# A change to a kernel

A Trainium2 kernel in Tile. Each change is traced through the code before it is run; then its result is given, and at the end why.

## The inputs

From the reference program:

~~~python
D_MODEL = 1024
BATCH = 1
SEQ = 256
DEPTH = 2
N_MIXERS = 2
N_LAYERS_A = (DEPTH + 1) // 2
N_LAYERS_B = DEPTH // 2
D_FF = 2752
FFN_HALF = 0.5
ROPE_THETA = 500000.0
ROT_FRAC = 4
Q_BLOCK = 128
EPS = 1e-6
N_MOD = 9
A_HEADS = 16
A_HEAD_DIM = 64
A_KV_DIM = 64
IDX_HEADS = 8
IDX_DIM = 64
TOPK_MAX = 256
A_Q = A_HEADS * A_HEAD_DIM
A_IN = A_Q + 2 * A_KV_DIM + IDX_HEADS * IDX_DIM + IDX_DIM + IDX_HEADS
B_HEADS = 8
B_HEAD_DIM = 64
B_V_DIM = 2 * B_HEAD_DIM
B_QK = 2 * B_HEADS * B_HEAD_DIM
B_IN = 2 * B_QK + B_HEADS * B_V_DIM
kernel_name = "hybrid_dsa_diffattn_macaron_adaln"
_drawn_inputs = setup_inputs
def setup_inputs(seed: int = 0) -> dict:
    key = jax.random.key(seed)
    ks = jax.random.split(key, 18)
    f32 = jnp.float32
    def nrm(k, shape, fan_in, scale=1.0):
        return jax.random.normal(k, shape, f32) * (scale * fan_in ** -0.5)
    x = jax.random.normal(ks[0], (BATCH, SEQ, D_MODEL), f32)
    c = jax.random.normal(ks[1], (BATCH, D_MODEL), f32)
    offsets = jax.random.randint(ks[2], (BATCH, 1), 0, 1024, dtype=jnp.int32)
    positions = offsets + jnp.arange(SEQ, dtype=jnp.int32)[None, :]
    return {
        "x": x,
        "c": c,
        "positions": positions,
        "ada_w": nrm(ks[3], (DEPTH, D_MODEL, N_MOD * D_MODEL), D_MODEL, 0.5),
        "ada_b": 0.02 * jax.random.normal(ks[4], (DEPTH, N_MOD * D_MODEL), f32),
        "pre_norm": 1.0 + 0.05 * jax.random.normal(ks[5], (DEPTH, 3, D_MODEL), f32),
        "post_norm": 1.0 + 0.05 * jax.random.normal(ks[6], (DEPTH, 3, D_MODEL), f32),
        "ffn_w_gate": nrm(ks[7], (DEPTH, 2, D_MODEL, D_FF), D_MODEL),
        "ffn_w_up": nrm(ks[8], (DEPTH, 2, D_MODEL, D_FF), D_MODEL),
        "ffn_w_down": nrm(ks[9], (DEPTH, 2, D_FF, D_MODEL), D_FF),
        "dsa_w_in": nrm(ks[10], (N_LAYERS_A, D_MODEL, A_IN), D_MODEL),
        "dsa_w_out": nrm(ks[11], (N_LAYERS_A, A_HEADS * A_KV_DIM, D_MODEL), A_HEADS * A_KV_DIM),
        "diff_w_in": nrm(ks[12], (N_LAYERS_B, D_MODEL, B_IN), D_MODEL),
        "diff_w_out": nrm(ks[13], (N_LAYERS_B, B_HEADS * B_V_DIM, D_MODEL), B_HEADS * B_V_DIM),
        "diff_lambda": 0.1 * jax.random.normal(ks[14], (N_LAYERS_B, 4, B_HEAD_DIM), f32),
        "diff_subln": 1.0 + 0.05 * jax.random.normal(ks[15], (N_LAYERS_B, B_V_DIM), f32),
    }
def setup_inputs(seed=0):
    import zlib
    import numpy as np
    out = dict(_drawn_inputs(seed))
    spreads = {}
    factors = {}
    for name, (base, spread) in spreads.items():
        noise = np.random.default_rng([zlib.crc32(name.encode()), seed]).standard_normal(out[name].shape)
        drawn = base * np.exp(spread * noise) if base else spread * noise
        out[name] = __import__('jax').numpy.asarray(drawn.astype(out[name].dtype))
    for name, factor in factors.items():
        out[name] = (out[name] * factor).astype(out[name].dtype)
    return out
~~~

## The kernel

This version passes the check below. Parts that the changes do not touch are left out, as marked.

~~~python
import math
from contextlib import ExitStack
import concourse.bass as bass
import concourse.tile as tile
from concourse import mybir
from concourse._compat import with_exitstack
F32 = mybir.dt.float32
F32R = mybir.dt.float32r
I32 = mybir.dt.int32
AF = mybir.ActivationFunctionType
OP = mybir.AluOpType
AX = mybir.AxisListType
PSUM = bass.MemoryType.PSUM
D = 1024
DFF = 2752
EPS = 1e-6
EPS_COL = 0.032
INV_FREQ = [500000.0 ** (-i / 16.0) for i in range(0, 16, 2)]
NEG = -1e30
LAM_INIT = 0.8 - 0.6 * math.exp(-0.3 * 1)
HALF = 480
JOINT = [[960, 512], [1472, 512], [1984, 512], [2496, 256]]
LAG = 5
WBUFS = 7
RAWBUFS = 5
URGENT = 300
LAGX = 2
LAGN = 3
FDEL = [1, 3]
SETUP = [54, 60]
APRI = 0
TPRI = [200, 200]
BGSTART = [29, 2, 0, 0, 0, 4]
BGEND = [2, 2, 6, 5, 6, 0]
PEJ = [3, 2, 2, 3]
PIECES = [(i * 256, 256) for i in range(4)]
BIGBUFS = 11
MODBUFS = 5
BGCUM = [20, 24, 40, 55, 60, 64]
def bcast_rows(ap, n):
    return bass.AP(tensor=ap.tensor, offset=ap.offset, ap=[[0, 128], [1, n]])
@with_exitstack
def trunk(ctx, tc, x, c, positions, ada_w, ada_b, pre_norm, post_norm, ffn_w_gate, ffn_w_up,
          ffn_w_down, dsa_w_in, dsa_w_out, diff_w_in, diff_w_out, diff_lambda, diff_subln, out):
    nc = tc.nc
    consts = ctx.enter_context(tc.tile_pool(name="consts", bufs=1))
    wpool = ctx.enter_context(tc.tile_pool(name="wpool", bufs=WBUFS))
    rawp = ctx.enter_context(tc.tile_pool(name="rawp", bufs=RAWBUFS))
    actp = ctx.enter_context(tc.tile_pool(name="actp", bufs=1))
    tmpp = ctx.enter_context(tc.tile_pool(name="tmpp", bufs=4))
    small = ctx.enter_context(tc.tile_pool(name="small", bufs=2))
    psum = ctx.enter_context(tc.tile_pool(name="psum", bufs=1, space=PSUM))
    def urgent():
        return tc.high_priority(offset=URGENT)
    def tmp(name, shape=(128, 1024), dt=F32):
        return tmpp.tile(list(shape), dt, name=name, tag="tmp")
    def big(name, shape, dt=F32):
        return actp.tile(list(shape), dt, name=name, tag="big", bufs=BIGBUFS)
    def acc_tile(name):
        return psum.tile([128, 2, 512], F32, name=name, tag="acc", bufs=2)
    def tr_tile(name):
        return psum.tile([128, 4, 128], F32, name=name, tag="tr", bufs=2)
    def s_tile(name):
        return psum.tile([128, 4, 128], F32, name=name, tag="sc", bufs=2)
    def half(hf):
        return slice(hf * 512, (hf + 1) * 512)
    def flat(t):
        return t.rearrange("p a b -> p (a b)")
    HT = consts.tile([128, 2, 2, 8, 128], F32R, name="HT")
    crow = consts.tile([128, 8], F32, name="crow")
    nc.sync.dma_start(crow, c.rearrange("o (p j) -> (o p) j", j=8))
    X = []
    for t in range(2):
        xt = consts.tile([128, D + 2], F32, name=f"x{t}")
        nc.vector.memset(xt[:, D:D + 2], EPS_COL)
        X.append(xt)
    epsc = consts.tile([128, 1], F32, name="epsc")
    nc.vector.memset(epsc, EPS)
    jp = tmp("jp", (128, 128), I32)
    nc.gpsimd.iota(jp, pattern=[[1, 128]], base=0, channel_multiplier=-1)
    ident = consts.tile([128, 128], F32, name="ident")
    nc.vector.tensor_scalar(ident, jp, 0.0, None, op0=OP.is_equal)
    negc = consts.tile([128, 256], F32, name="negc")
    nc.vector.memset(negc[:, 0:128], 0.0)
    nc.vector.tensor_scalar(negc[:, 128:256], jp, 0.0, -NEG, op0=OP.is_gt, op1=OP.mult)
    ones = consts.tile([128, 128], F32, name="ones")
    nc.vector.memset(ones, 1.0)
    onesr = consts.tile([128, 128], F32R, name="onesr")
    nc.vector.tensor_copy(onesr, ones)
    mhalf = consts.tile([128, 8], F32, name="mhalf")
    nc.vector.memset(mhalf, -0.5)
    scond = consts.tile([128, 8], F32, name="scond")
    nc.scalar.activation(scond, crow, AF.Silu)
    cos2 = consts.tile([128, 2, 16], F32, name="cos2")
    sin2 = consts.tile([128, 2, 16], F32, name="sin2")
    lamneg = consts.tile([128, 1], F32, name="lamneg")
    sublnc = consts.tile([128, 1], F32, name="sublnc")
    def setup_rope():
        pi = small.tile([128, 2], I32, name="pi", bufs=1)
        nc.sync.dma_start(pi, positions.rearrange("o (t p) -> p (o t)", p=128))
        pf = small.tile([128, 2], F32, name="pf", bufs=1)
        nc.vector.tensor_copy(pf, pi)
        invf = small.tile([128, 8], F32, name="invf", bufs=1)
        for i in range(8):
            nc.vector.memset(invf[:, i:i + 1], INV_FREQ[i])
        ang = small.tile([128, 2, 8], F32, name="ang", bufs=1)
        for t in range(2):
            nc.vector.tensor_scalar(ang[:, t, :], invf, pf[:, t:t + 1], None, op0=OP.mult)
        kk = small.tile([128, 2, 8], F32, name="kk", bufs=1)
        magic = 12582912.0
        nc.vector.tensor_scalar(kk, ang, 1.0 / (2 * math.pi), magic, op0=OP.mult, op1=OP.add)
        nc.vector.tensor_scalar(kk, kk, magic, None, op0=OP.subtract)
        c1 = 6.28125
        c2 = math.floor((2 * math.pi - c1) * 2 ** 19) / 2 ** 19
        c3 = 2 * math.pi - c1 - c2
        for cc in (c1, c2, c3):
            nc.vector.scalar_tensor_tensor(ang, kk, -cc, ang, op0=OP.mult, op1=OP.add)
        nc.vector.tensor_scalar(ang, ang, math.pi, -math.pi, op0=OP.min, op1=OP.max)
        an = small.tile([128, 2, 8], F32, name="an", bufs=1)
# ... lines 120 to 126 left out
    def setup_diff():
        lb = small.tile([128, 4, 64], F32, name="lb", bufs=1)
        nc.sync.dma_start(lb.rearrange("p a b -> p (a b)"), bcast_rows(diff_lambda, 256))
        pr = small.tile([128, 2, 64], F32, name="lpr", bufs=1)
        nc.vector.tensor_tensor(pr, lb[:, 0:4:2, :], lb[:, 1:4:2, :], op=OP.mult)
        sm = small.tile([128, 2], F32, name="lsm", bufs=1)
        nc.vector.tensor_reduce(sm, pr, AX.X, OP.add)
        nc.scalar.activation(sm, sm, AF.Exp)
        nc.vector.tensor_tensor(lamneg, sm[:, 1:2], sm[:, 0:1], op=OP.subtract)
        nc.vector.tensor_scalar(lamneg, lamneg, -LAM_INIT, None, op0=OP.add)
        nc.sync.dma_start(sublnc, diff_subln.rearrange("o d -> d o"))
        nc.vector.tensor_scalar(sublnc, sublnc, 1.0 - LAM_INIT, None, op0=OP.mult)
    blocks = []
    block_of = []
    def add_matrix(w, k_tot, c0, n, r0=0):
        for k0 in range(0, k_tot, 256):
            rows = min(256, k_tot - k0)
            for j in range((rows + 127) // 128):
                block_of.append((len(blocks), j))
            blocks.append((w, r0 + k0, rows, c0, n, False))
    def add_joint(w, c0, n):
        rows = 128 * 1024 // n
        for k0 in range(0, D, rows):
            block_of.append((len(blocks), 0))
            blocks.append((w, k0, rows, c0, n, True))
    def add_ffn(l, s):
        gate, up, down = ffn_w_gate[l, s], ffn_w_up[l, s], ffn_w_down[l, s]
        if (l, s) == (0, 0):
            for k0 in range(0, D, 256):
                b = len(blocks)
                block_of.extend([(b, 0), (b + 1, 0), (b, 1), (b + 1, 1)])
                blocks.append((gate, k0, 256, 0, 2 * HALF, False))
                blocks.append((up, k0, 256, 0, HALF, False))
            add_matrix(up, D, HALF, HALF)
        else:
            add_matrix(gate, D, 0, 2 * HALF)
            add_matrix(up, D, 0, 2 * HALF)
        for c0, n in JOINT:
            add_joint(gate, c0, n)
            add_joint(up, c0, n)
        add_matrix(down, 2 * HALF, 0, D)
        add_matrix(down, DFF - 2 * HALF, 0, D, r0=2 * HALF)
# ... lines 169 to 179 left out
    W = {}
    def halves_of(raw, hl):
        nc.scalar.copy(hl[0], raw)
        nc.vector.tensor_tensor(hl[1], raw, hl[0].bitcast(F32), op=OP.subtract)
    def make_block(b):
        w, k0, rows, c0, n, joint = blocks[b]
        src = w[k0:k0 + rows, c0:c0 + n]
        if joint:
            raw = rawp.tile([128, rows // 128, n], F32, name="raw", tag="raw")
            nc.sync.dma_start(raw, src.rearrange("(j p) n -> p j n", p=128))
            hl = wpool.tile([128, 2, rows // 128, n], F32R, name="wj", tag="whl")
            halves_of(raw, (hl[:, 0], hl[:, 1]))
            return [hl]
        raw = rawp.tile([128, 2, 1024], F32, name="raw", tag="raw")
        full = rows // 128
        rest = rows - full * 128
        nc.sync.dma_start(raw[:, 0:full, 0:n], src[0:full * 128].rearrange("(j p) n -> p j n", p=128))
        if rest:
            for p in (0, 64):
                nc.sync.dma_start(raw[p:p + 64, full, 0:n], src[full * 128:rows])
        made = []
        for j in range(full + (1 if rest else 0)):
            r = 128 if j < full else rest
            hl = wpool.tile([128, 2, 1024], F32R, name="whl", tag="whl")
            nc.scalar.copy(hl[:, 0, 0:n], raw[:, j, 0:n])
            nc.vector.tensor_tensor(hl[0:r, 1, 0:n], raw[0:r, j, 0:n], hl[0:r, 0, 0:n].bitcast(F32), op=OP.subtract)
            made.append(hl)
        return made
    def weight(i):
        b, j = block_of[i]
        if b not in W:
            W[b] = make_block(b)
        return W[b][j]
    pos = [0, 0]
    def mm(t, acc, a_hl, k, halves, first, last, rows=128):
        w = weight(pos[t])
        pos[t] += 1
        hi = a_hl[0:rows, 0, k, :]
        lo = a_hl[:, 1, k, :]
        seq = []
        if rows == 128:
            steps = ((hi, 0, 128), (hi, 1, 128), (lo, 0, 128))
        else:
            steps = ((a_hl[:, 0, k, :], 0, 128), (hi, 1, rows))
        for lhs, part, r in steps:
            c0 = 0
            for hf, n in enumerate(halves):
                seq.append((hf, lhs, w[0:r, part, c0:c0 + n], n))
                c0 += n
        if last:
            seq.sort(key=lambda m: m[0])
        seen = set()
        for i, (hf, lhs, rhs, n) in enumerate(seq):
            nc.tensor.matmul(acc[:, hf, 0:n], lhs, rhs, start=(first and hf not in seen),
                             stop=(last and i % 3 == 2))
            seen.add(hf)
    def mm_joint(acc, k0, n, first, last):
        w = weight(pos[0])
        pos[0] += 1
        pos[1] += 1
        kt = 1024 // n
        nb = n // 128
        a = acc.rearrange("p a (b m) -> p (a b) m", m=256)
        for j in range(kt):
            for b in range(nb):
                for i, (wp, hp) in enumerate(((0, 0), (0, 1), (1, 0))):
                    nc.tensor.matmul(a[:, b, :], w[:, wp, j, b * 128:(b + 1) * 128], HT[:, :, hp, k0 + j, :],
                                     start=(first and j == 0 and i == 0 and b % 2 == 0),
                                     stop=(last and j == kt - 1 and i == 2), skip_group_check=True)
    MOD = {}
    def mod_tile(n, name):
        MOD.setdefault(n, {})[name] = t = consts.tile([128, D], F32, name=name, tag="mod", bufs=MODBUFS)
        return t
    def ada_items(n, part):
        l, s = divmod(n, 3)
        c0 = (3 * s + part) * D
        box = {}
        def begin():
            box["a"] = a = mod_tile(n, ("sh", "g", "pg")[part])
            nc.gpsimd.memset(a, 0.0)
            nc.sync.dma_start(a[0:1, :], ada_b[l:l + 1, c0:c0 + 1024])
        def go(i):
            raw = rawp.tile([128, 2, 1024], F32, name="araw", tag="raw")
            nc.sync.dma_start(raw, ada_w[l, :, c0:c0 + 1024].rearrange("(p j) n -> p j n", j=8)[:, 2 * i:2 * i + 2, :])
            a = box["a"]
            with tc.high_priority(offset=APRI):
                for j in range(2):
                    nc.vector.scalar_tensor_tensor(a, raw[:, j, :], scond[:, 2 * i + j:2 * i + j + 1], a,
                                                   op0=OP.mult, op1=OP.add)
        def end():
            a = box["a"]
            hl = rawp.tile([128, 2, 1024], F32R, name="ahl", tag="raw")
            if part:
                pb = tmp("pnb")
                nc.sync.dma_start(pb, bcast_rows((post_norm if part == 2 else pre_norm)[l, s], D))
            nc.scalar.copy(hl[:, 0, :], a)
            nc.vector.tensor_tensor(hl[:, 1, :], a, hl[:, 0, :].bitcast(F32), op=OP.subtract)
            m = a
            for hf in range(2):
                sl = half(hf)
                ps = tr_tile("ps_m")
                nc.tensor.matmul(flat(ps), onesr, hl[:, 0, sl], start=True, stop=False)
                nc.tensor.matmul(flat(ps), onesr, hl[:, 1, sl], start=False, stop=True)
                if part == 0:
                    nc.scalar.copy(m[:, sl], flat(ps))
                elif part == 1:
                    nc.vector.scalar_tensor_tensor(m[:, sl], flat(ps), 1.0, pb[:, sl], op0=OP.add, op1=OP.mult)
                else:
                    nc.vector.scalar_tensor_tensor(m[:, sl], flat(ps), 1.0 if s == 1 else 0.5, pb[:, sl],
                                                   op0=OP.mult, op1=OP.mult)
        def item(i):
            if i == 0:
                begin()
            go(i)
            if i == 3:
                end()
# ... lines 296 to 317 left out
        ps = flat(tr_tile("ps_mod0"))[:, 0:2 * n]
# ... lines 319 to 330 left out
        nc.tensor.matmul(ps, ones, flat(a), start=False, stop=True)
        nc.vector.scalar_tensor_tensor(m["g"][:, c], ps[:, n:2 * n], 1.0, pn, op0=OP.add, op1=OP.mult)
        nc.scalar.copy(m["sh"][:, c], ps[:, 0:n])
    def rstd_of(ss, n, name):
        r = small.tile([128, 8], F32, name=name, tag="rstd", bufs=4)
        nc.vector.tensor_scalar(r[:, 0:n], ss, EPS, None, op0=OP.add)
        nc.gpsimd.tensor_tensor(r[:, 0:n], r[:, 0:n], mhalf[:, 0:n], op=OP.pow)
        return r
    def split(dst, part, src, rows=128):
        nc.scalar.copy(dst[0:rows, 0, part, :], src)
        nc.vector.tensor_tensor(dst[0:rows, 1, part, :], src, dst[0:rows, 0, part, :].bitcast(F32),
                                op=OP.subtract)
    def normed(t):
        xt = X[t]
        ss = small.tile([128, 2], F32, name="ss", tag="ss", bufs=4)
        r = small.tile([128, 1], F32, name="rstd", tag="rstd1", bufs=4)
        for hf, w in enumerate((512, 513)):
            junk = tmp("junk", (128, 513))
            nc.scalar.activation(junk[:, 0:w], xt[:, hf * 512:hf * 512 + w], AF.Square, scale=1.0 / 32,
                                 accum_out=ss[:, hf:hf + 1])
        nc.scalar.activation(r, ss[:, 0:1], AF.Identity, bias=ss[:, 1:2])
        nc.gpsimd.tensor_tensor(r, r, mhalf[:, 0:1], op=OP.pow)
        return r, HT[:, t]
    def modulated(n, t, r, hT, k0, m):
        c = slice(k0 * 128, (k0 + m) * 128)
        h = tmp("h", (128, m * 128))
        nc.vector.tensor_tensor(h, X[t][:, c], MOD[n]["g"][:, c], op=OP.mult)
        nc.vector.scalar_tensor_tensor(h, h, r, MOD[n]["sh"][:, c], op0=OP.mult, op1=OP.add)
        ps = tr_tile("ps_x")
        for j in range(m):
            nc.tensor.transpose(ps[:, j, :], h[:, j * 128:(j + 1) * 128], ident)
        split(hT, slice(k0, k0 + m), ps[:, 0:m, :])
    FIRST = {}
# ... lines 364 to 376 left out
    def prenorm(t, n):
        r, hT = normed(t)
        for q in range(2):
            modulated(n, t, r, hT, 4 * q, 4)
        return hT
    def transposed(hT, src, q, scale=None):
        ps = tr_tile("ps_a")
        for j in range(4):
            k = 4 * q + j
            nc.tensor.transpose(ps[:, j, :], src[:, k * 128:(k + 1) * 128], ident)
        if scale is None:
            split(hT, slice(4 * q, 4 * q + 4), ps)
        else:
            c = slice(4 * q, 4 * q + 4)
            nc.scalar.activation(hT[:, 0, c, :], ps, AF.Copy, scale=scale)
            nc.vector.scalar_tensor_tensor(hT[:, 1, c, :], ps, scale, hT[:, 0, c, :].bitcast(F32),
                                           op0=OP.mult, op1=OP.subtract)
    def postnorm(t, y, n, last=False):
        ss = small.tile([128, 2], F32, name="ssy", tag="ssy", bufs=4)
        r = small.tile([128, 1], F32, name="rstdy", tag="rstd1", bufs=4)
        u = tmp("u")
        for hf in range(2):
# ... lines 399 to 404 left out
        for hf in range(2):
            nc.vector.tensor_tensor(u[:, half(hf)], y[:, hf, :], MOD[n]["pg"][:, half(hf)], op=OP.mult)
        for hf in range(2):
            h = half(hf)
            nc.vector.scalar_tensor_tensor(X[t][:, h], u[:, h], r, X[t][:, h], op0=OP.mult, op1=OP.add)
            if last:
                nc.sync.dma_start(out[0, t * 128:(t + 1) * 128, h], X[t][:, h])
    def matmuls(t, acc, a_hl, halves, k_tiles=8):
        for k in range(k_tiles):
            yield
            mm(t, acc, a_hl, k, halves, k == 0, k == k_tiles - 1)
    JOINED = {}
    def ffn(t, n):
# ... lines 418 to 491 left out
        y = acc_tile("ydown")
        for k, (a, rows) in enumerate(acts):
            yield
            mm(t, y, a, 0, (512, 512), k == 0, k == len(acts) - 1, rows=rows)
        with urgent():
            postnorm(t, y, n, last=(n == 5))
    def rope(v, g, t):
        ab = tmp("rab", (128, 2, 16, 16))
        a, b = ab[:, 0], ab[:, 1]
        cs = cos2[:, t, None, :].to_broadcast([128, g, 16])
        s0 = sin2[:, t, None, 0:8].to_broadcast([128, g, 8])
        s1 = sin2[:, t, None, 8:16].to_broadcast([128, g, 8])
        nc.vector.tensor_tensor(a[:, 0:g, :], v[:, :, 0:16], cs, op=OP.mult)
        nc.vector.tensor_tensor(b[:, 0:g, 0:8], v[:, :, 8:16], s0, op=OP.mult)
        nc.vector.tensor_tensor(b[:, 0:g, 8:16], v[:, :, 0:8], s1, op=OP.mult)
        nc.vector.tensor_tensor(v[:, :, 0:16], a[:, 0:g, :], b[:, 0:g, :], op=OP.add)
    SH = {}
    def blocks_T(src, n, dst=None, hl=None):
        for q in range(0, n, 4):
            m = min(4, n - q)
            ps = tr_tile("ps_b")
            for j in range(m):
                nc.tensor.transpose(ps[:, j, :], src[:, (q + j) * 128:(q + j + 1) * 128], ident)
            if dst is not None:
                nc.scalar.copy(dst(q, m), ps[:, 0:m, :])
            if hl is not None:
                nc.scalar.copy(hl(0, q, m), ps[:, 0:m, :])
                nc.vector.tensor_tensor(hl(1, q, m), ps[:, 0:m, :], hl(0, q, m).bitcast(F32), op=OP.subtract)
    def product(out, lhs, rhs):
        if not isinstance(lhs, tuple):
            nc.tensor.matmul(out, lhs, rhs, start=True, stop=True)
            return
        for i, (a, b) in enumerate(((0, 0), (0, 1), (1, 0))):
            nc.tensor.matmul(out, lhs[a], rhs[b], start=(i == 0), stop=(i == 2), skip_group_check=True)
    def softmax(P, nk, S, negmask, mn, sums, h0):
        for i, si in enumerate(S):
            nc.vector.tensor_tensor_reduce(P[:, i, 0:nk], si, negmask, 1.0, 3.4e38, OP.add, OP.min,
                                           mn[:, h0 + i:h0 + i + 1])
        for i in range(len(S)):
            nc.scalar.activation(P[:, i, 0:nk], P[:, i, 0:nk], AF.Exp, bias=mn[:, h0 + i:h0 + i + 1], scale=-1.0,
                                 accum_out=sums[:, h0 + i:h0 + i + 1])
    def pipelined(n, stages):
        for i in range(n + len(stages) - 1):
            for d in range(len(stages) - 1, -1, -1):
                if stages[d] and 0 <= i - d < n:
                    stages[d](i - d)
    def dsa(t, n):
        with urgent():
            nk = 128 * (t + 1)
            nb = t + 1
            keys = slice(t * 128, (t + 1) * 128)
            hT = prenorm(t, n)
            if t == 0:
                SH["kk"] = small.tile([128, 2, 128], F32, name="kk32", bufs=1)
                SH["kkhl"] = big("kkhl", (128, 2, 2, 256), F32R)
                SH["v"] = small.tile([128, 2, 64], F32, name="vdsa", bufs=1)
            kk, kkhl, v = SH["kk"], SH["kkhl"], SH["v"]
        pa = acc_tile("projA")
        yield from matmuls(t, pa, hT, (384, 328))
        with urgent():
            A = tmp("pA", (128, 712))
            nc.scalar.copy(A[:, 0:384], pa[:, 0, 0:384])
            nc.scalar.copy(A[:, 384:712], pa[:, 1, 0:328])
            rope(A[:, 128:704].rearrange("p (g d) -> p g d", d=64), 9, t)
            rope(A[:, 0:64].rearrange("p (g d) -> p g d", d=64), 1, t)
            kd = tmp("kd", (128, 2, 2, 64))
            nc.vector.tensor_copy(kd[:, 0], A[:, None, 0:64].to_broadcast([128, 2, 64]))
            nc.vector.tensor_copy(kd[:, 1], A[:, None, 640:704].to_broadcast([128, 2, 64]))
            wi = small.tile([128, 8], F32, name="wi")
            nc.vector.tensor_scalar(wi, A[:, 704:712], 8 ** -0.5 * 64 ** -0.5, None, op0=OP.mult)
            nc.vector.tensor_copy(v[:, t, :], A[:, 64:128])
            kdf = kd.rearrange("p a b d -> p (a b d)")
            sw = big("score", (128, 3, 256))
            score, work, negbias = sw[:, 0, 0:nk], sw[:, 1, 0:nk], sw[:, 2, 0:nk]
            if t == 0:
                qiT = big("qi32", (128, 4, 128))
                qT = big("q32", (128, 8, 128))
                blocks_T(A[:, 128:640], 4, dst=lambda i, m: qiT[:, i:i + m, :])
                blocks_T(kdf, 2, dst=lambda i, m: kk[:, i:i + m, :], hl=lambda p, i, m: kkhl[:, p, i:i + m, keys])
            else:
                qiT = [big("qihl", (128, 2, 4, 128), F32R)]
                qT = [big("qhl", (128, 2, 4, 128), F32R) for _ in range(2)]
                blocks_T(A[:, 128:640], 4, hl=lambda p, i, m: qiT[0][:, p, i:i + m, :])
                blocks_T(kdf, 2, hl=lambda p, i, m: kkhl[:, p, i:i + m, keys])
            def qk(out, qt, which, h):
                p = slice(64 * (h % 2), 64 * (h % 2) + 64)
                b = h // 2
                if t == 0:
                    product(out, qt[p, b, :], kk[p, which, :])
                else:
                    product(out, (qt[b // 4][p, 0, b % 4, :], qt[b // 4][p, 1, b % 4, :]),
                            (kkhl[p, 0, which, :], kkhl[p, 1, which, :]))
            per = 512 // nk
            groups = []
            for g in range(0, 16, 2 * per):
                for par in range(2):
                    groups.append([g + par + 2 * j for j in range(per)])
            box = {}
            def logits(gi):
                S = flat(s_tile("dsaL"))
                for j, i in enumerate(groups[gi]):
                    qk(S[:, j * nk:(j + 1) * nk], qiT, 1, i)
                rl = big("relu", (128, 512))
                nc.scalar.activation(rl, S, AF.Relu)
                box[gi] = rl
            def score_up(gi):
                for j, i in enumerate(groups[gi]):
                    nc.vector.scalar_tensor_tensor(score, box[gi][:, j * nk:(j + 1) * nk], wi[:, i:i + 1],
                                                   score if i else negc[:, 256 - nk:256],
                                                   op0=OP.mult, op1=OP.add if i else OP.subtract)
            pipelined(2 * nb, [logits, score_up])
        with tc.high_priority(offset=TPRI[t]):
            m8 = small.tile([128, 8], F32, name="m8")
# ... lines 605 to 609 left out
            nc.vector.tensor_scalar(negbias, work, -2e38, -NEG, op0=OP.is_gt, op1=OP.mult)
            nc.vector.tensor_tensor(negbias, negbias, negc[:, 256 - nk:256], op=OP.add)
        qa = acc_tile("projQ")
        yield from matmuls(t, qa, hT, (512, 512))
        with urgent():
            q = tmp("q")
            for hf in range(2):
                nc.scalar.activation(q[:, half(hf)], qa[:, hf, :], AF.Copy, scale=-0.125)
            rope(q.rearrange("p (g d) -> p g d", d=64), 16, t)
            if t == 0:
                blocks_T(q, 8, dst=lambda i, m: qT[:, i:i + m, :])
            else:
                blocks_T(q, 8, hl=lambda p, i, m: qT[i // 4][:, p, 0:m, :])
            O = acc_tile("dsaO")
            sums = small.tile([128, 16], F32, name="sums")
            mn = small.tile([128, 16], F32, name="mn")
            upg = per // 2
            sb, pb, ptb = {}, {}, {}
            def heads_of(u):
                return groups[u // upg][2 * (u % upg):2 * (u % upg) + 2]
            def scores(u):
                g = u // upg
                if u % upg == 0:
                    sb[g] = flat(s_tile("dsaS"))
                    for j, h in enumerate(groups[g]):
                        qk(sb[g][:, j * nk:(j + 1) * nk], qT, 0, h)
            def soft(u):
                PP = big("PP", (128, 2, 512))
                P = PP[:, 0].rearrange("p (a b) -> p a b", b=256)
                j = 2 * (u % upg)
                softmax(P, nk, [sb[u // upg][:, (j + i) * nk:(j + i + 1) * nk] for i in range(2)], negbias, mn, sums,
                        2 * u)
                pb[u] = P, PP[:, 1].rearrange("p (a b) -> p a b", b=128)
            def turn(u):
                ps = tr_tile("ps_p")
                for i in range(2):
                    for b in range(nb):
                        nc.tensor.transpose(ps[:, i * nb + b, :], pb[u][0][:, i, b * 128:(b + 1) * 128], ident)
                PT = pb[u][1]
                nc.scalar.copy(PT[:, 0:2 * nb, :], ps[:, 0:2 * nb, :])
                ptb[u] = PT
            def values(u):
                for i, h in enumerate(heads_of(u)):
                    for b in range(nb):
                        nc.tensor.matmul(flat(O)[:, h * 64:(h + 1) * 64], ptb[u][:, i * nb + b, :], v[:, b, :],
                                         start=(b == 0), stop=(b == nb - 1), skip_group_check=True)
            rs = small.tile([128, 16], F32, name="rsd")
            o = tmp("o")
            oT = HT[:, t]
            def finish(u):
                if u % 4 < 3:
                    return
                hf = u // 4
                rv = rs[:, 8 * hf:8 * hf + 8].rearrange("p (g j c) -> p g j c", j=per, c=2)
                sv = sums[:, 8 * hf:8 * hf + 8].rearrange("p (g c j) -> p g c j", c=2, j=per)
                for c2 in range(2):
                    nc.vector.reciprocal(rv[:, :, :, c2], sv[:, :, c2, :])
                nc.vector.tensor_tensor(o[:, half(hf)].rearrange("p (h d) -> p h d", d=64),
                                        O[:, hf, :].rearrange("p (h d) -> p h d", d=64),
                                        rs[:, hf * 8:(hf + 1) * 8, None].to_broadcast([128, 8, 64]), op=OP.mult)
                transposed(oT, o, hf)
            pipelined(8, [scores, soft, turn, values] + [None] * FDEL[0] + [finish])
        y = acc_tile("ydsa")
        yield from matmuls(t, y, oT, (512, 512))
        with urgent():
            postnorm(t, y, n)
    def diff(t, n):
        with urgent():
            nk = 128 * (t + 1)
            nb = t + 1
            keys = slice(t * 128, (t + 1) * 128)
            hT = prenorm(t, n)
            if t == 0:
                SH["khl"] = [[big("diffk", (128, 4, 256), F32R) for _ in range(2)] for _ in range(2)]
                SH["kq"] = [big("diffkq", (128, 8, 128)) for _ in range(2)]
            kq, khl = SH["kq"], SH["khl"]
        ka = acc_tile("projK")
        yield from matmuls(t, ka, hT, (512, 512))
        with urgent():
            k = tmp("ksb")
            for hf in range(2):
                nc.scalar.copy(k[:, half(hf)], ka[:, hf, :])
            rope(k.rearrange("p (g d) -> p g d", d=64), 16, t)
            blocks_T(k, 8, dst=(lambda i, m: kq[0][:, i:i + m, :]) if t == 0 else None,
                     hl=lambda p, i, m: khl[p][i // 4][:, 0:m, keys])
        qa = acc_tile("projQd")
        yield from matmuls(t, qa, hT, (512, 512))
        with urgent():
            q = tmp("qd")
            for hf in range(2):
                nc.scalar.activation(q[:, half(hf)], qa[:, hf, :], AF.Copy, scale=-0.125)
            rope(q.rearrange("p (g d) -> p g d", d=64), 16, t)
            if t == 0:
                blocks_T(q, 8, dst=lambda i, m: kq[1][:, i:i + m, :])
            else:
                qT = [big("diffq", (128, 2, 4, 128), F32R) for _ in range(2)]
                blocks_T(q, 8, hl=lambda p, i, m: qT[i // 4][:, p, 0:m, :])
            def qk(out, cc, h):
                p = slice(64 * (h % 2), 64 * (h % 2) + 64)
                b = h // 2
                if t == 0:
                    product(out, kq[1][p, 4 * cc + b, :], kq[0][p, 4 * cc + b, :])
                else:
                    product(out, (qT[cc][p, 0, b, :], qT[cc][p, 1, b, :]), (khl[0][cc][p, b, :], khl[1][cc][p, b, :]))
            mn = small.tile([128, 16], F32, name="mn")
            sums = small.tile([128, 16], F32, name="sums")
            rs = small.tile([128, 16], F32, name="rsd")
            ss = small.tile([128, 8], F32, name="sso")
            per = 256 // nk
            order = []
            for g in range(0, 8, 2 * per):
                for par in range(2):
                    order += [g + par + 2 * j for j in range(per)]
            sb, pb, ptb = {}, {}, {}
            def scores(u):
                if u % per == 0:
                    sb[u // per] = flat(s_tile("diffS"))
                    for j in range(per):
                        for cc in range(2):
                            a = (2 * j + cc) * nk
                            qk(sb[u // per][:, a:a + nk], cc, order[u + j])
            def soft(u):
                h = order[u]
                P = big("Pd", (128, 2, 256))
                S = sb[u // per]
                j = u % per
                softmax(P, nk, [S[:, (2 * j + cc) * nk:(2 * j + cc + 1) * nk] for cc in range(2)],
                        negc[:, 256 - nk:256], mn, sums, 2 * h)
                pb[u] = P
            def blend(u):
                h = order[u]
                P = pb[u]
                f = rs[:, h:h + 1]
                nc.vector.reciprocal(f, sums[:, 2 * h + 1:2 * h + 2])
                nc.vector.tensor_scalar(f, f, sums[:, 2 * h:2 * h + 1], lamneg, op0=OP.mult, op1=OP.mult)
                nc.vector.scalar_tensor_tensor(P[:, 0, 0:nk], P[:, 1, 0:nk], f, P[:, 0, 0:nk],
                                               op0=OP.mult, op1=OP.add)
            together = 4 // nb
            PT = [big("PTd", (128, 8, 128)) for _ in range(nb)]
            tb = {}
            def turn(u):
                if u % together == 0:
                    tb[0] = tr_tile("ps_p")
                p0 = nb * (u % together)
                for b in range(nb):
                    nc.tensor.transpose(tb[0][:, p0 + b, :], pb[u][:, 0, b * 128:(b + 1) * 128], ident)
                if u % together == together - 1:
                    a = nb * (u + 1) - 4
                    nc.scalar.copy(PT[a // 8][:, a % 8:a % 8 + 4, :], tb[0])
            pipelined(8, [scores, soft, blend, turn])
        va = acc_tile("projV")
        yield from matmuls(t, va, hT, (512, 512))
        with urgent():
            SH["v", t] = big("diffv", (128, 1024))
            for hf in range(2):
                nc.scalar.copy(SH["v", t][:, half(hf)], va[:, hf, :])
            O = acc_tile("diffO")
            Of = flat(O)
            def values(u):
                h = order[u]
                for b in range(nb):
                    a = nb * u + b
                    nc.tensor.matmul(Of[:, h * 128:(h + 1) * 128], PT[a // 8][:, a % 8, :],
                                     SH["v", b][:, h * 128:(h + 1) * 128], start=(b == 0), stop=(b == nb - 1),
                                     skip_group_check=True)
            o = tmp("od")
            oT = HT[:, t]
            def finish(u):
# ... lines 778 to 781 left out
                e = small.tile([128, 4], F32, name="epss")
# ... lines 783 to 792 left out
                transposed(oT, o, hf, scale=sublnc[:, 0:1])
            pipelined(8, [values] + [None] * FDEL[1] + [finish])
        y = acc_tile("ydiff")
        yield from matmuls(t, y, oT, (512, 512))
        with urgent():
            postnorm(t, y, n)
    SUB = [ffn, dsa, ffn, ffn, diff, ffn]
    FSTEP = 16 + 2 * sum(8 * w // 1024 for _, w in JOINT) + (2 * HALF + 127) // 128 + (DFF - 2 * HALF) // 128
    NSTEP = [FSTEP + 8, 24, FSTEP, FSTEP, 32, FSTEP]
    ENDS = [sum(NSTEP[:n + 1]) for n in range(6)]
    bg = []
    made = [0]
    CUM = [0] + BGCUM
    def stream(t):
        for n in range(6):
            yield from SUB[n](t, n)
    def background():
        p = max(pos)
        n = min(i for i in range(6) if p <= ENDS[i])
        i = p - (ENDS[n] - NSTEP[n])
        while later and p >= later[0][0]:
            later.pop(0)[1]()
        i0 = BGSTART[n]
        part = min(1.0, max(0.0, (i - i0) / (NSTEP[n] - BGEND[n] - i0)))
        want = CUM[n] + math.ceil(part * (CUM[n + 1] - CUM[n]))
        while made[0] < want:
            bg[made[0]]()
            made[0] += 1
# ... lines 821 to 829 left out
    def lag():
        left = min(e - pos[0] for e in ENDS if e >= pos[0])
        return LAG + (LAGX if left < LAGN else 0)
    waits = False
    while alive[0] or alive[1]:
        t = 0 if alive[0] and not waits and (pos[0] - pos[1] < lag() or not alive[1]) else 1
        waits = False
        if alive[t]:
            try:
                waits = next(gens[t]) == "wait"
            except StopIteration:
                alive[t] = False
        background()
_INS = ['x', 'c', 'positions', 'ada_w', 'ada_b', 'pre_norm', 'post_norm', 'ffn_w_gate', 'ffn_w_up',
        'ffn_w_down', 'dsa_w_in', 'dsa_w_out', 'diff_w_in', 'diff_w_out', 'diff_lambda', 'diff_subln']
def kernel(**inputs):
    import numpy as _np
    import concourse.bacc as _bacc
    from concourse.bass_utils import run_bass_kernel_spmd as _run
    nc = _bacc.Bacc("TRN2", target_bir_lowering=False, num_devices=1)
    arrays, args = {}, []
    for name in _INS:
        a = _np.ascontiguousarray(inputs[name])
        arrays[f"in_{name}_dram"] = a
        args.append(nc.dram_tensor(f"in_{name}_dram", a.shape, mybir.dt.from_np(a.dtype), kind="ExternalInput").ap())
    args.append(nc.dram_tensor("out_0_dram", (1, 256, 1024), F32, kind="ExternalOutput").ap())
# ... lines 856 to 860 left out
~~~

## The check

Each version is built for the chip and then run in the instruction-level simulator with its race detector on. The run must end, and the outputs must be finite and agree with the reference within bounds. A version can fail by a data race, a semaphore race, a deadlock, NaN or inf, wrong values, a read of memory that it has not written, or a refusal by the build. The simulator fills memory that was never written with NaN and refuses most reads of bytes that still belong to an earlier tile. Tile gives a tile its slot at its first write; tiles of one tag take their slots in the order in which the code first writes them, while other ready work may be reordered; a deadlock over slots is found when the kernel is built. The race detector takes semaphore waits and drains, with what follows from them, as order. Queue order serves between TensorE's matmuls and transposes, except in the row-tile case below; on another engine it does not order a compute instruction's write after an earlier compute instruction's read, whatever the distance. It also counts as data races, when nothing orders them, two engines on one PSUM bank and 32-partition quadrant, reads included; two matmuls from different row tiles of one tiling mode into one bank and quadrant; and two Pool instructions in which different Q7 cores both read or both write the same 16 partitions, the cores being counted from each operand's start partition. A wait on an engine's compute instruction covers its earlier compute instructions. Most reads of SBUF or PSUM bytes last written under another tensor's name are refused, padding included.

## Change 1, to the kernel above

~~~diff
--- before.py
+++ after.py
@@ -34,7 +34,7 @@
 BGEND = [2, 2, 6, 5, 6, 0]
 PEJ = [3, 2, 2, 3]
 PIECES = [(i * 256, 256) for i in range(4)]
-BIGBUFS = 11
+BIGBUFS = 14
 MODBUFS = 5
 BGCUM = [20, 24, 40, 55, 60, 64]
 def bcast_rows(ap, n):
@@ -203,6 +203,8 @@
             hl = wpool.tile([128, 2, 1024], F32R, name="whl", tag="whl")
             nc.scalar.copy(hl[:, 0, 0:n], raw[:, j, 0:n])
             nc.vector.tensor_tensor(hl[0:r, 1, 0:n], raw[0:r, j, 0:n], hl[0:r, 0, 0:n].bitcast(F32), op=OP.subtract)
+            if r < 128:
+                nc.gpsimd.memset(hl[r:128, 1, 0:n].bitcast(F32), 0.0)
             made.append(hl)
         return made
     def weight(i):
@@ -214,24 +216,23 @@
     def mm(t, acc, a_hl, k, halves, first, last, rows=128):
         w = weight(pos[t])
         pos[t] += 1
-        hi = a_hl[0:rows, 0, k, :]
+        hi = a_hl[:, 0, k, :]
         lo = a_hl[:, 1, k, :]
         seq = []
+        steps = [(hi, 0), (hi, 1)]
         if rows == 128:
-            steps = ((hi, 0, 128), (hi, 1, 128), (lo, 0, 128))
-        else:
-            steps = ((a_hl[:, 0, k, :], 0, 128), (hi, 1, rows))
-        for lhs, part, r in steps:
+            steps.append((lo, 0))
+        for lhs, part in steps:
             c0 = 0
             for hf, n in enumerate(halves):
-                seq.append((hf, lhs, w[0:r, part, c0:c0 + n], n))
+                seq.append((hf, lhs, w[:, part, c0:c0 + n], n))
                 c0 += n
         if last:
             seq.sort(key=lambda m: m[0])
         seen = set()
         for i, (hf, lhs, rhs, n) in enumerate(seq):
             nc.tensor.matmul(acc[:, hf, 0:n], lhs, rhs, start=(first and hf not in seen),
-                             stop=(last and i % 3 == 2))
+                             stop=(last and i % len(steps) == len(steps) - 1))
             seen.add(hf)
     def mm_joint(acc, k0, n, first, last):
         w = weight(pos[0])
@@ -542,8 +543,8 @@
             keys = slice(t * 128, (t + 1) * 128)
             hT = prenorm(t, n)
             if t == 0:
-                SH["kk"] = small.tile([128, 2, 128], F32, name="kk32", bufs=1)
-                SH["kkhl"] = big("kkhl", (128, 2, 2, 256), F32R)
+                SH["kk"] = small.tile([128, 2, 2, 128], F32, name="kk32", bufs=1)
+                SH["kkhl"] = [big("kkhl", (128, 2, 2, 256), F32R) for _ in range(2)]
                 SH["v"] = small.tile([128, 2, 64], F32, name="vdsa", bufs=1)
             kk, kkhl, v = SH["kk"], SH["kkhl"], SH["v"]
         pa = acc_tile("projA")
@@ -554,43 +555,44 @@
             nc.scalar.copy(A[:, 384:712], pa[:, 1, 0:328])
             rope(A[:, 128:704].rearrange("p (g d) -> p g d", d=64), 9, t)
             rope(A[:, 0:64].rearrange("p (g d) -> p g d", d=64), 1, t)
-            kd = tmp("kd", (128, 2, 2, 64))
-            nc.vector.tensor_copy(kd[:, 0], A[:, None, 0:64].to_broadcast([128, 2, 64]))
-            nc.vector.tensor_copy(kd[:, 1], A[:, None, 640:704].to_broadcast([128, 2, 64]))
+            kd = tmp("kd", (128, 2, 4, 64))
+            nc.gpsimd.memset(kd[:, :, 1:3, :], 0.0)
+            nc.vector.tensor_copy(kd[:, 0, 0:4:3, :], A[:, None, 0:64].to_broadcast([128, 2, 64]))
+            nc.vector.tensor_copy(kd[:, 1, 0:4:3, :], A[:, None, 640:704].to_broadcast([128, 2, 64]))
             wi = small.tile([128, 8], F32, name="wi")
             nc.vector.tensor_scalar(wi, A[:, 704:712], 8 ** -0.5 * 64 ** -0.5, None, op0=OP.mult)
             nc.vector.tensor_copy(v[:, t, :], A[:, 64:128])
-            kdf = kd.rearrange("p a b d -> p (a b d)")
+            def keys_T(which):
+                blocks_T(kd[:, which].rearrange("p b d -> p (b d)"), 2,
+                         dst=(lambda i, m: kk[:, which]) if t == 0 else None,
+                         hl=lambda p, i, m: kkhl[which][:, p, :, keys])
             sw = big("score", (128, 3, 256))
             score, work, negbias = sw[:, 0, 0:nk], sw[:, 1, 0:nk], sw[:, 2, 0:nk]
             if t == 0:
                 qiT = big("qi32", (128, 4, 128))
                 qT = big("q32", (128, 8, 128))
                 blocks_T(A[:, 128:640], 4, dst=lambda i, m: qiT[:, i:i + m, :])
-                blocks_T(kdf, 2, dst=lambda i, m: kk[:, i:i + m, :], hl=lambda p, i, m: kkhl[:, p, i:i + m, keys])
+                keys_T(1)
+                keys_T(0)
             else:
                 qiT = [big("qihl", (128, 2, 4, 128), F32R)]
                 qT = [big("qhl", (128, 2, 4, 128), F32R) for _ in range(2)]
                 blocks_T(A[:, 128:640], 4, hl=lambda p, i, m: qiT[0][:, p, i:i + m, :])
-                blocks_T(kdf, 2, hl=lambda p, i, m: kkhl[:, p, i:i + m, keys])
-            def qk(out, qt, which, h):
-                p = slice(64 * (h % 2), 64 * (h % 2) + 64)
-                b = h // 2
+                keys_T(1)
+                keys_T(0)
+            def qk(out, qt, which, b):
                 if t == 0:
-                    product(out, qt[p, b, :], kk[p, which, :])
+                    product(out, qt[:, b, :], flat(kk[:, which]))
                 else:
-                    product(out, (qt[b // 4][p, 0, b % 4, :], qt[b // 4][p, 1, b % 4, :]),
-                            (kkhl[p, 0, which, :], kkhl[p, 1, which, :]))
+                    product(out, (qt[b // 4][:, 0, b % 4, :], qt[b // 4][:, 1, b % 4, :]),
+                            (flat(kkhl[which][:, 0]), flat(kkhl[which][:, 1])))
             per = 512 // nk
-            groups = []
-            for g in range(0, 16, 2 * per):
-                for par in range(2):
-                    groups.append([g + par + 2 * j for j in range(per)])
+            groups = [list(range(g, g + per)) for g in range(0, 16, per)]
             box = {}
             def logits(gi):
                 S = flat(s_tile("dsaL"))
-                for j, i in enumerate(groups[gi]):
-                    qk(S[:, j * nk:(j + 1) * nk], qiT, 1, i)
+                for j in range(0, per, 2):
+                    qk(S[:, j * nk:(j + 2) * nk], qiT, 1, groups[gi][j] // 2)
                 rl = big("relu", (128, 512))
                 nc.scalar.activation(rl, S, AF.Relu)
                 box[gi] = rl
@@ -631,8 +633,8 @@
                 g = u // upg
                 if u % upg == 0:
                     sb[g] = flat(s_tile("dsaS"))
-                    for j, h in enumerate(groups[g]):
-                        qk(sb[g][:, j * nk:(j + 1) * nk], qT, 0, h)
+                    for j in range(0, per, 2):
+                        qk(sb[g][:, j * nk:(j + 2) * nk], qT, 0, groups[g][j] // 2)
             def soft(u):
                 PP = big("PP", (128, 2, 512))
                 P = PP[:, 0].rearrange("p (a b) -> p a b", b=256)
@@ -660,10 +662,7 @@
                 if u % 4 < 3:
                     return
                 hf = u // 4
-                rv = rs[:, 8 * hf:8 * hf + 8].rearrange("p (g j c) -> p g j c", j=per, c=2)
-                sv = sums[:, 8 * hf:8 * hf + 8].rearrange("p (g c j) -> p g c j", c=2, j=per)
-                for c2 in range(2):
-                    nc.vector.reciprocal(rv[:, :, :, c2], sv[:, :, c2, :])
+                nc.vector.reciprocal(rs[:, 8 * hf:8 * hf + 8], sums[:, 8 * hf:8 * hf + 8])
                 nc.vector.tensor_tensor(o[:, half(hf)].rearrange("p (h d) -> p h d", d=64),
                                         O[:, hf, :].rearrange("p (h d) -> p h d", d=64),
                                         rs[:, hf * 8:(hf + 1) * 8, None].to_broadcast([128, 8, 64]), op=OP.mult)
@@ -681,7 +680,7 @@
             hT = prenorm(t, n)
             if t == 0:
                 SH["khl"] = [[big("diffk", (128, 4, 256), F32R) for _ in range(2)] for _ in range(2)]
-                SH["kq"] = [big("diffkq", (128, 8, 128)) for _ in range(2)]
+                SH["kq"] = big("diffkq", (128, 8, 128))
             kq, khl = SH["kq"], SH["khl"]
         ka = acc_tile("projK")
         yield from matmuls(t, ka, hT, (512, 512))
@@ -690,8 +689,16 @@
             for hf in range(2):
                 nc.scalar.copy(k[:, half(hf)], ka[:, hf, :])
             rope(k.rearrange("p (g d) -> p g d", d=64), 16, t)
-            blocks_T(k, 8, dst=(lambda i, m: kq[0][:, i:i + m, :]) if t == 0 else None,
+            blocks_T(k, 8, dst=(lambda i, m: kq[:, i:i + m, :]) if t == 0 else None,
                      hl=lambda p, i, m: khl[p][i // 4][:, 0:m, keys])
+            if t == 0:
+                qP = [big("diffq", (128, 8, 128)) for _ in range(2)]
+            else:
+                qP = [[big("diffq", (128, 2, 4, 128), F32R) for _ in range(2)] for _ in range(2)]
+            for par in range(2):
+                z = slice(64 - 64 * par, 128 - 64 * par)
+                for qt in [qP[par]] if t == 0 else qP[par]:
+                    nc.gpsimd.memset(qt[z].bitcast(F32), 0.0)
         qa = acc_tile("projQd")
         yield from matmuls(t, qa, hT, (512, 512))
         with urgent():
@@ -699,27 +706,31 @@
             for hf in range(2):
                 nc.scalar.activation(q[:, half(hf)], qa[:, hf, :], AF.Copy, scale=-0.125)
             rope(q.rearrange("p (g d) -> p g d", d=64), 16, t)
-            if t == 0:
-                blocks_T(q, 8, dst=lambda i, m: kq[1][:, i:i + m, :])
-            else:
-                qT = [big("diffq", (128, 2, 4, 128), F32R) for _ in range(2)]
-                blocks_T(q, 8, hl=lambda p, i, m: qT[i // 4][:, p, 0:m, :])
+            for cc in range(2):
+                ps = tr_tile("ps_b")
+                for j in range(4):
+                    nc.tensor.transpose(ps[:, j, :], q[:, (4 * cc + j) * 128:(4 * cc + j + 1) * 128], ident)
+                for par in range(2):
+                    z = slice(64 * par, 64 * par + 64)
+                    if t == 0:
+                        nc.scalar.copy(qP[par][z, 4 * cc:4 * cc + 4, :], ps[z])
+                    else:
+                        hi, lo = qP[par][cc][z, 0], qP[par][cc][z, 1]
+                        nc.scalar.copy(hi, ps[z])
+                        nc.vector.tensor_tensor(lo, ps[z], hi.bitcast(F32), op=OP.subtract)
             def qk(out, cc, h):
-                p = slice(64 * (h % 2), 64 * (h % 2) + 64)
-                b = h // 2
+                b, par = h // 2, h % 2
                 if t == 0:
-                    product(out, kq[1][p, 4 * cc + b, :], kq[0][p, 4 * cc + b, :])
+                    product(out, qP[par][:, 4 * cc + b, :], kq[:, 4 * cc + b, :])
                 else:
-                    product(out, (qT[cc][p, 0, b, :], qT[cc][p, 1, b, :]), (khl[0][cc][p, b, :], khl[1][cc][p, b, :]))
+                    qt = qP[par][cc]
+                    product(out, (qt[:, 0, b, :], qt[:, 1, b, :]), (khl[0][cc][:, b, :], khl[1][cc][:, b, :]))
             mn = small.tile([128, 16], F32, name="mn")
             sums = small.tile([128, 16], F32, name="sums")
             rs = small.tile([128, 16], F32, name="rsd")
             ss = small.tile([128, 8], F32, name="sso")
             per = 256 // nk
-            order = []
-            for g in range(0, 8, 2 * per):
-                for par in range(2):
-                    order += [g + par + 2 * j for j in range(per)]
+            order = list(range(8))
             sb, pb, ptb = {}, {}, {}
             def scores(u):
                 if u % per == 0:
@@ -846,7 +857,7 @@
     import numpy as _np
     import concourse.bacc as _bacc
     from concourse.bass_utils import run_bass_kernel_spmd as _run
-    nc = _bacc.Bacc("TRN2", target_bir_lowering=False, num_devices=1)
+    nc = _bacc.Bacc("TRN2", target_bir_lowering=False, num_devices=1, dynamic_dma_scratch_size=2048)
     arrays, args = {}, []
     for name in _INS:
         a = _np.ascontiguousarray(inputs[name])
~~~

### Trace

1. The hunks, in diff order.
- `BIGBUFS` 11 to 14: tag "big", three more slots.
- `make_block`: a Pool memset of `hl[r:128, 1, 0:n]` when `r < 128`.
- `mm`: full-partition operands, with two or three `steps`.
- `dsa` set-up: `kk` becomes [128,2,2,128] and `kkhl` two big tiles.
- `dsa` keys: `kd` becomes [128,2,4,64] with a Pool memset of its middle, plus `keys_T`. `qk` takes a head pair and `groups` become consecutive heads.
- `logits`, `scores`: two heads per product. `finish`: one plain reciprocal.
- `diff`: `kq` becomes one tile. `qP` holds two (t=0) or four (t=1) tiles, half-zeroed by Pool and half-filled by ScalarE/VectorE. `qk` is full height and `order` is 0..7.
- `kernel`: `dynamic_dma_scratch_size=2048`.

2. Space. The largest printed big tile is 4 KiB: (8,128), (2,2,256) or (2,512) fp32. Three slots add 12288 bytes, and `kk32` grows from 1024 to 2048, so 13312 bytes in all. The Trainium skill's SBUF page puts the descriptor scratch at 16 KiB per partition. Read as bytes per partition, 2048 gives back 14336, so the total falls by 1024 against the limit. Every printed DMA is on `nc.sync`, and that page ties the scratch to SWDGE. The big tiles of `ffn` are left out, so the absolute total cannot be formed; the difference fits.

3. `mm` with `rows=64`. Does the full-height second step add wrong terms? The down matrix with k_tot=960 has a last block of 192 rows: `full`=1, `rest`=64. `raw` gets both halves by `for p in (0, 64)`, and `nc.scalar.copy(hl[:, 0, 0:n], raw[:, j, 0:n])` fills part 0 on 128 partitions. VectorE fills part 1 on 0:64 and the memset fills 64:128 with zero. The step `(hi, 1)` therefore adds zero for the upper rows, where the old code read only 0:64. `(hi, 0)` is unchanged. The activation's upper half was already read by the old first step, so it is written.

4. `stop`: for 128 rows there are six entries sorted by half, so i=2 and i=5 stop. The 64-row tile is number 7 of the down chain and 14 tiles of 128 rows follow it, so `last` falls on a 128-row tile. The arithmetic is unchanged.

5. `kd`. `kd[:, which]` flattened is [k,0,0,k], 256 columns. `blocks_T(..., 2)` makes one trip with m=2. Block 0 transposed is k on partitions 0-63 and zero on 64-127; block 1 is the reverse. `dst` is `kk[:, which]`, [128,2,128], matching `ps[:, 0:2, :]`; `hl` is `kkhl[which][:, p, :, keys]`, the same shape. A full-height product with query block b puts head 2b in the first nk columns and 2b+1 in the next.

6. Widths. For t=0, nk=128, per=4: j=0 and 2 write columns 0:256 and 256:512. For t=1, nk=256, per=2: one product of 512 columns, one bank. The indexer runs `pipelined(2 * nb, ...)`: two groups of four, or four of two, so eight heads either way. `score_up` meets i=0 first. `heads_of(u)` gives 2u, 2u+1 for upg 2 and 1, so `sums` column 2u+i is head 2u+i and the plain reciprocal matches.

7. `diff` arithmetic. `qP[par]` is zero on the other parity's 64 partitions and holds q on its own, so a product with the whole key block gives the right head. Zeroing covers `qt[z]`, filling covers the complement over cc=0,1; no byte stays unwritten. VectorE's `lo` has one PSUM and one SBUF input, both starting on the same partition. `order` is 0..7; the old t=0 order 0,2,1,3,4,6,5,7 also closed heads 0-3 before 4-7. The lines of `finish` that are left out are not judged.

8. Slots. First writes in `diff`: khl 4, kq 1, qP(t=0) 2, qP(t=1) 4 make 11, with t=1 about five steps behind. Three slots stay for `Pd`. `Pd` 3 needs the release of `Pd` 0, which comes from `turn(0)`, issued before `soft(3)`. `PTd` at u=3 then takes another freed `Pd`. Later khl 4, qP(t=1) 4, PTd(t=0) 1 and PTd(t=1) 2 make 11, leaving three for `Pd`. No cycle appears in the printed lines.

9. Pool neighbours. The old printed Pool instructions (`iota`, `memset(a, 0.0)` and the `OP.pow` calls) all start at partition 0 and cover 128. Core k then serves 16k..16k+15 in each of them. The new memsets `hl[r:128, 1, 0:n]` with r=64 and `qt[z]` with z=64:128 (par=0) start at 64. Counted from the start partition, cores 0-3 write partitions 64-127 there, while in a full-height Pool write cores 4-7 write those partitions. Is there always a wait between two such instructions?

10. Take `qP` at t=0. Its memset has no input; by its tile accesses it waits for the big slot's former users. Near it on the Pool queue sits `nc.gpsimd.tensor_tensor(r, r, mhalf[:, 0:1], op=OP.pow)` from `normed(1)` in `diff`, written 128 high. t=1 begins once t=0 leads by about five steps; t=0's memset comes after its eight projK steps. That pow depends on X[1] only and the memset on neither X[1] nor `r`. A slot freed by the previous `ffn` is freed before that pow, so its release does not cover the pow. The GPSIMD page states that a core starts instruction N+1 as soon as its share of N is done, so queue order orders nothing between cores 0-3 and 4-7.

11. Take the `hl` memset in a down block. It waits for a wpool slot. The background `nc.gpsimd.memset(a, 0.0)` of `ada_items`, 128 high, waits for a "mod" slot. Neither reads the other's bytes, and neither slot's release follows from the other memset in general. Down blocks occur in four ffn sub-layers beside the running background stream, so many such pairs arise. The pairs qt[64:128] against qt[0:64] are harmless: cores 0-3 write different partitions.

12. Does it matter that the bytes differ? The check names cores that both read or both write the same 16 partitions, and two reads of one location could not conflict by data. The rule therefore goes by partitions, and distinct tiles do not excuse the pair. Tile's dependencies follow tile accesses, and likely only those, so it adds no wait between unrelated tiles.

13. Remaining doubt: `.bitcast(F32)` memsets feed F32R matmuls. Zero is exact in either form; whether the builder wants an F32R producer is not shown.

14. Weighing: arithmetic, slots and space close. The half-height Pool memsets starting at 64 stand beside full-height Pool writes with no wait between them, in `diff` and in the down blocks. The forecast is a data race between Pool instructions; a build refusal over the bitcast zeros is the lesser possibility.

Verdict before the run: it fails with a data race (chance of passing: 36 in 100).

### Result

The version passed the check. It also gave the right result on a Trainium2 chip.

## Why change 1 passed

A near version deadlocked:

~~~text
DeadlockException: Deadlock detected!
Tile diffS_6981 (needed by I-6982, InstMatmult from kernel.py::523) is waiting for a slot of tag 'sc' of pool 'psum' (bufs=2); all of that tag's slots are held by diffS_6939, diffS_6957.
Tile Pd_6944 (needed by I-6945, InstCustomDveAnt from kernel.py::529) is waiting for a slot of tag 'big' of pool 'actp' (bufs=11); all of that tag's slots are held by diffk_6507, diffk_6508, diffk_6509, diffk_6510, diffkq_6511, diffq_6512, diffq_6513, diffq_6658, diffq_6659, diffq_6660, diffq_6661.
[cut]
~~~

From that version to this one:

~~~diff
--- before.py
+++ after.py
@@ -35,5 +35,5 @@
 PEJ = [3, 2, 2, 3]
 PIECES = [(i * 256, 256) for i in range(4)]
-BIGBUFS = 11
+BIGBUFS = 14
 MODBUFS = 5
 BGCUM = [20, 24, 40, 55, 60, 64]
@@ -682,4 +682,15 @@
                 SH["khl"] = [[big("diffk", (128, 4, 256), F32R) for _ in range(2)] for _ in range(2)]
                 SH["kq"] = big("diffkq", (128, 8, 128))
+            kq, khl = SH["kq"], SH["khl"]
+        ka = acc_tile("projK")
+        yield from matmuls(t, ka, hT, (512, 512))
+        with urgent():
+            k = tmp("ksb")
+            for hf in range(2):
+                nc.scalar.copy(k[:, half(hf)], ka[:, hf, :])
+            rope(k.rearrange("p (g d) -> p g d", d=64), 16, t)
+            blocks_T(k, 8, dst=(lambda i, m: kq[:, i:i + m, :]) if t == 0 else None,
+                     hl=lambda p, i, m: khl[p][i // 4][:, 0:m, keys])
+            if t == 0:
                 qP = [big("diffq", (128, 8, 128)) for _ in range(2)]
             else:
@@ -689,14 +700,4 @@
                 for qt in [qP[par]] if t == 0 else qP[par]:
                     nc.gpsimd.memset(qt[z].bitcast(F32), 0.0)
-            kq, khl = SH["kq"], SH["khl"]
-        ka = acc_tile("projK")
-        yield from matmuls(t, ka, hT, (512, 512))
-        with urgent():
-            k = tmp("ksb")
-            for hf in range(2):
-                nc.scalar.copy(k[:, half(hf)], ka[:, hf, :])
-            rope(k.rearrange("p (g d) -> p g d", d=64), 16, t)
-            blocks_T(k, 8, dst=(lambda i, m: kq[:, i:i + m, :]) if t == 0 else None,
-                     hl=lambda p, i, m: khl[p][i // 4][:, 0:m, keys])
         qa = acc_tile("projQd")
         yield from matmuls(t, qa, hT, (512, 512))
@@ -857,5 +858,5 @@
     import concourse.bacc as _bacc
     from concourse.bass_utils import run_bass_kernel_spmd as _run
-    nc = _bacc.Bacc("TRN2", target_bir_lowering=False, num_devices=1, dynamic_dma_scratch_size=8192)
+    nc = _bacc.Bacc("TRN2", target_bir_lowering=False, num_devices=1, dynamic_dma_scratch_size=2048)
     arrays, args = {}, []
     for name in _INS:
~~~

The weakest place is the "big" tag in `diff`. Before t=0 writes its first `Pd`, eleven longer-lived tiles are first written: four `diffk`, one `diffkq`, two `diffq` for t=0 and four for t=1. The near version's message lists exactly those as holders of all 11 slots. `Pd` then cannot start. The softmax that writes it cannot free a `diffS`, so tag "sc" fills too.

`BIGBUFS = 14` leaves three slots. Those suffice for `Pd`: `pipelined` emits `turn(0)`, the last reader of `Pd` 0, ahead of `soft(3)`.

The extra 3 × 4096 = 12288 bytes are only partly met by `dynamic_dma_scratch_size=2048`: read as bytes per partition, going down from the near version's 8192 gives back 6144, and the rest must have been free.

Moving the `qP` memsets behind projK shortens their life. Alone it likely would not suffice (not run): by `LAG` and `LAGX`, t=1 passes its eighth step before t=0's scores begin after step 16.

That a tile takes its slot at its first write comes from the check, and that the eleven tiles still hold theirs comes from the message.

The values hold because `nc.gpsimd.memset(qt[z].bitcast(F32), 0.0)` and the copies into the other 64 partitions fill every byte of `qP`. The zeros cancel the other head in the full-height product.

The trace in hindsight. Steps 10 and 11, the end of step 12 and step 14 went wrong; step 9's count of the cores is right. Steps 10 and 11 took the half-height memsets to be unordered against full-height Pool instructions, without showing that no wait orders them. Step 12 ended with "so it adds no wait between unrelated tiles", and step 14 rested the verdict on that. The missing order was not shown. Step 12's reading that distinct tiles do not excuse a pair agrees with the check.

The printed code showed that no printed Pool instruction shares `qt` or the padded `hl` with those memsets: the consumers are matmuls, which Tile makes wait. That alone does not clear a pair, since the check's Pool rule goes by partitions and not by bytes. The Trainium skill's GPSIMD warning concerns a Pool read of partitions that another core wrote, and no Pool instruction reads these bytes. By the check's rule, waits must order each such pair; which waits, the pass does not tell.

Step 8's 4 + 1 + 2 + 4 = 11 matches the message, and it found the three spare slots. Steps 2 to 7 stand on recount.

To carry over. When a change adds tiles to a shared tag, count the long-lived ones first written before the short-lived ones, and check that enough slots remain. Before forecasting a Pool race from half-height operands, name the two instructions and the partitions they share, and rule out each wait between them, direct or indirect.
